# A change to a kernel

A Trainium2 kernel in raw Bass. Each change is traced through the code before it is run; then its result is given, and at the end why.

## The inputs

From the reference program:

~~~python
D_MODEL = 1024
BATCH = 1
SEQ = 256
DEPTH = 2
CHUNK = 64
N_MIXERS = 2
POOL_WINDOWS = (2, 4, 8, 16)
POOL_GROUPS = len(POOL_WINDOWS)
POOL_GW = D_MODEL // POOL_GROUPS
N_HEADS = 16
HEAD_DIM = D_MODEL // N_HEADS
LEFT_CHUNKS = 8
BAND_CHUNKS = LEFT_CHUNKS + 1
BAND = BAND_CHUNKS * CHUNK
REL_CLIP = 256
D_FF = 2816
CONV_W = 3
N_A = (DEPTH + 1) // 2
N_B = DEPTH // 2
EPS = 1e-6
DEPTH_2 = 1
RET_HEADS = 8
RET_DK = 64
RET_DV = 128
RET_CHUNK = 128
ROPE_BASE = 10000.0
SB_HEADS = 8
SB_DH = 64
SB_BLOCK = 128
PEER_HEADS = 8
N_KEYS = 128
N_EXPERTS = N_KEYS * N_KEYS
PEER_TOPK = 16
PEER_DKEY = 256
PEER_CHUNK = 128
RET_QK = RET_HEADS * RET_DK
RET_V = RET_HEADS * RET_DV
SB_W = SB_HEADS * SB_DH
IN_SIZES = (RET_QK, RET_QK, RET_V, RET_V, SB_W, SB_W, SB_W, D_MODEL, D_MODEL)
IN_WIDTH = sum(IN_SIZES)
_drawn_inputs = setup_inputs
def setup_inputs(seed=0):
    out = dict(first_inputs(seed))
    for name, value in second_inputs(seed + 1).items():
        if name != "x":
            out[name + "_2"] = value
    return out
def setup_inputs(seed=0):
    import zlib
    import numpy as np
    out = dict(_drawn_inputs(seed))
    spreads = {}
    factors = {'attn_q_norm': 8.0,
     'attn_k_norm': 8.0,
     'attn_rel_bias': 3.495,
     'ffn_conv_b': 3.16,
     'norm_attn_2': 3.824,
     'ret_q_norm_2': 7.126,
     'ret_k_norm_2': 7.228,
     'ret_group_norm_2': 20.917,
     'sb_q_norm_2': 32.76,
     'sb_k_norm_2': 30.467,
     'norm_ffn_2': 28.128}
    for name, (base, spread) in spreads.items():
        noise = np.random.default_rng([zlib.crc32(name.encode()), seed]).standard_normal(out[name].shape)
        drawn = base * np.exp(spread * noise) if base else spread * noise
        out[name] = __import__('jax').numpy.asarray(drawn.astype(out[name].dtype))
    for name, factor in factors.items():
        out[name] = (out[name] * factor).astype(out[name].dtype)
    return out
~~~

## The kernel

This version passes the check below. Parts that the changes do not touch are left out, as marked.

~~~python
import math
from contextlib import ExitStack
import numpy as np
import concourse.bass as bass
from concourse import mybir
F = mybir.dt.float32
R = mybir.dt.float32r
U32 = mybir.dt.uint32
B16 = mybir.dt.bfloat16
ALU = mybir.AluOpType
ACT = mybir.ActivationFunctionType
AX = mybir.AxisListType.X
T = 256
D = 1024
KD = D // 128
FF = 2816
JF = FF // 128
EPS = 1e-6
# ... lines 19 to 71 left out
ORDER = _order()
N_BLOCKS = len(ORDER)
AT = {name: b for b, name in enumerate(ORDER)}
ENTRY = [0, AT["gate0", 0], AT["qk", 0], AT["gate1", 0], AT["sqk", 0], AT["pq", 0]]
GAIN = ["mix_norm0", "ffn_norm0", "mix_norm1", "ffn_norm1", "norm_attn_2", "norm_ffn_2"]
SECOND = [b + 1 for b in ENTRY[1:]]
ATT, MIX, PQ, UP, WP = AT["qk", 0], AT["sqk", 0], AT["pq", 0], AT["u", 0], AT["w", 0]
NQUAD = T // 4
ROUTED = 42
# ... lines 81 to 88 stand in the diff
for _b in range(N_BLOCKS):
# ... lines 90 to 96 stand in the diff
    _made[high_on_pool(_b)] += 1
    HIGH.append((high_on_pool(_b), _made[high_on_pool(_b)]))
# ... lines 99 to 115 stand in the diff
    return 4 * meets_before(c)
# ... lines 117 to 124 left out
SPANS = ((0, 128), (128, 384))
TURN_SLOT = {27: 0, 42: 1}
def build(nc, wall, par, con, xt, rel, keys, out):
    ctx = ExitStack()
    with ctx:
        def sb(name, shape, dt=F, where=None):
            return (where or ctx).enter_context(nc.sbuf_tensor(name, shape, dt))
        def sem(name):
            return ctx.enter_context(nc.semaphore(name))
# ... lines 134 to 138 left out
        NHALF, ONEC = sb("NHALF", [128, 2, 8]), sb("ONEC", [128, 1])
        RN = sb("RN", [128, T])
        SM = [sb(f"SM{i}", [128, 2]) for i in range(3)]
        bank = [ctx.enter_context(nc.psum_tensor(f"ps{i}", [128, 512], F)) for i in range(8)]
# ... lines 143 to 146 left out
        def acc(m, first=0):
# ... lines 148 to 154 left out
        NR = [sb(f"NR{i}", [128, 8, 2, 8], F, early) for i in range(3)]
# ... lines 156 to 161 left out
            FH, FL = sb("FH", [128, 3, T], R, ph), sb("FL", [128, 3, T], R, ph)
        with ExitStack() as ph:
            B = sb("B", [128, 16, 384], F, ph)
            Q, K = sb("Q", [128, KD, T], F, ph), sb("K", [128, KD, T], F, ph)
            VN = sb("VN", [128, 2, D], F, ph)
            SS, PT = sb("SS", [128, 16, 384], F, ph), sb("PT", [128, 16, 384], F, ph)
            MX, NM, SE, RC = (sb(n, [128, 32], F, ph) for n in ("MX", "NM", "SE", "RC"))
            with ExitStack() as sub:
                ANAT, ASQ = (sb(n, [128, 2, 2, 512], F, sub) for n in ("ANAT", "ASQ"))
            AH, AL = sb("AH", [128, KD, T], R, ph), sb("AL", [128, KD, T], R, ph)
        with ExitStack() as ph:
# ... lines 173 to 177 left out
            DEC = sb("DEC", [128, 8, 384], F, ph)
# ... lines 179 to 181 left out
            SBH, SBL = sb("SBH", [128, 4, T], R, ph), sb("SBL", [128, 4, T], R, ph)
            ZS, LS, NS = (sb(n, [128, 2, 768], F, ph) for n in ("ZS", "LS", "NS"))
            RP = sb("RP", [128, 2, T], F, ph)
# ... lines 185 to 190 stand in the diff
        early.close()
        with ExitStack() as ph:
            IOTA = sb("IOTA", [128, 128], F, ph)[:, :]
# ... lines 194 to 234 left out
        s_const, s_bs, s_xb, s_pn, s_pm = (sem(n) for n in ("s_const", "s_bs", "s_xb", "s_pn", "s_pm"))
        s_v0, s_a1, s_v1, s_cv, s_silu, s_srn, s_v3, s_gh, s_gl = (sem(n) for n in (
            "s_v0", "s_a1", "s_v1", "s_cv", "s_silu", "s_srn", "s_v3", "s_gh", "s_gl"))
        s_ev, s_evn, s_hsum, s_hms, s_hpow, s_hinv, s_htr, s_hrt, s_hsel, s_hfin = (sem(n) for n in (
            "s_ev", "s_evn", "s_hsum", "s_hms", "s_hpow", "s_hinv", "s_htr", "s_hrt", "s_hsel", "s_hfin"))
        s_em, s_nsq, s_nq, s_nred, s_nms, s_npw, s_niv, s_nsc, s_nt, s_nev = (sem(n) for n in (
# ... lines 241 to 248 stand in the diff
        s_xin, s_xn, s_qt, s_pqk, s_scm, s_sc, s_route, s_gt, s_rtr = (sem(n) for n in (
            "s_xin", "s_xn", "s_qt", "s_pqk", "s_scm", "s_sc", "s_route", "s_gt", "s_rtr"))
        s_oh, s_pd, s_pp, s_bt, s_mm, s_mc, s_gel, s_tmg, s_xo = (sem(n) for n in (
            "s_oh", "s_pd", "s_pp", "s_bt", "s_mm", "s_mc", "s_gel", "s_tmg", "s_xo"))
        def wait_low(eng, b):
            pool_made, n = LOW[b]
            eng.wait_ge(s_lop if pool_made else s_lo, n)
        def low(eng, b):
            pool_made, n = HIGH[b]
            eng.wait_ge(s_hip if pool_made else s_hi, n)
            wh, wl = WH[:, b % NSPLIT, :], WL[:, b % NSPLIT, :]
            ins = eng.tensor_tensor(wl, RAW[:, b % NRAW, :], wh.bitcast(F), ALU.subtract)
            ins.then_inc(s_lop if LOW[b][0] else s_lo, 1)
# ... lines 262 to 299 left out
        def pool_program(pool):
            def power(r):
                pool.wait_ge(s_ms, r + 1)
                pool.tensor_tensor(SM[0][:, :], SM[1][:, :], NHALF[:, 0, 0:2], ALU.pow).then_inc(s_pw, 1)
            def group_power(g):
# ... lines 305 to 311 stand in the diff
                pool.wait_ge(s_blk, b - NSPLIT + 1)
# ... lines 313 to 319 stand in the diff
            at_b, at_s = PCOL["pool_b"], PCOL["pool_scale"]
# ... lines 321 to 325 left out
            def ffn(l):
                for j in range(JF):
                    q = JF * l + j
                    pool.wait_ge(s_silu, q + 1)
# ... lines 330 to 351 stand in the diff
                low_if_mine(b + 2)
                if high_on_pool(b + 2):
                    high(b + 2)
        def scalar_program(act):
            def high(b):
                act.wait_ge(d_raw[b % NRAW], 16 * (b // NRAW + 1))
                if b >= NSPLIT:
                    act.wait_ge(s_blk, b - NSPLIT + 1)
                act.activation(WH[:, b % NSPLIT, :], RAW[:, b % NRAW, :], ACT.Copy).then_inc(s_hi, 1)
            def enter(r):
                b0 = ENTRY[r]
# ... lines 363 to 462 left out
            def exps(m):
                act.wait_ge(s_neg, m + 1)
                for i, (lo, hi) in enumerate(SPANS):
                    for a in range(2):
                        c, h = 4 * m + 2 * i + a, 2 * m + a
                        act.activation(SS[:, h, lo:hi], SS[:, h, lo:hi], ACT.Exp, bias=NM[:, c:c + 1],
                                       accum_out=SE[:, c:c + 1]).then_inc(s_exp, 1)
            def weights_copied(m):
# ... lines 471 to 484 stand in the diff
                if n == 24:
# ... lines 486 to 522 stand in the diff
                    act.wait_ge(s_rtl, 2 * m - 2)
                act.activation(LS[:, m % 2, 0:512], bank[2][:, :], ACT.Copy).then_inc(s_uy, 1)
            def retention_centred(m):
                act.wait_ge(s_u3, m + 1)
                act.activation(LS[:, m % 2, 0:512], bank[3][:, :], ACT.Copy).then_inc(s_uc, 1)
            def retention_high(m):
                for a in range(2):
                    h = 2 * m + a
                    act.wait_ge(s_ug, h + 1)
                    act.activation(RTH[:, h, :], LS[:, m % 2, T * a:T * a + T], ACT.Copy).then_inc(s_rth, 1)
# ... lines 533 to 540 stand in the diff
                if n == 24:
# ... lines 542 to 559 stand in the diff
                        act.activation(RG[:, 4 * k:4 * k + 4, :], RG[:, 4 * k:4 * k + 4, :], ACT.Silu).then_inc(s_rgs, 1)
                if n in GATED_SLOT:
# ... lines 562 to 645 left out
        def tensor_program(pe):
            def mm(o, l, r, start, stop):
                return pe.matmul(o, l, r, start=start, stop=stop, skip_group_check=True)
# ... lines 649 to 664 left out
            def block(b, o, hi=HH, lo=HL, per_k=None, half=None, done_k=None):
                wait_low(pe, b)
                project(b, o, hi, lo, KD, 0, per_k, half, done_k).then_inc(s_blk, 1)
            def accumulate(b, hi, lo, first=False, free=None, at=0):
                wait_low(pe, b)
                wh, wl = WH[:, b % NSPLIT, :], WL[:, b % NSPLIT, :]
                for m in range(KD):
                    if free is not None and m % 2 == 0:
# ... lines 673 to 683 stand in the diff
                        ins.then_inc(s_blk, 1)
                    elif i:
                        ins.then_inc(s_acc, 1)
# ... lines 687 to 735 left out
            def ffn(l):
                base = JF * l
# ... lines 738 to 740 left out
                for j in range(1, JF):
                    if j >= 2:
                        pe.wait_ge(s_v3, base + j - 1)
                    block(AT[f"val{l}", j], bank[5 + 2 * (j % 2)][:, 0:T])
                    if j < JF - 1:
                        pe.wait_ge(s_v0, base + j)
                        block(AT[f"gate{l}", j + 1], bank[4 + 2 * ((j + 1) % 2)][:, 0:T])
# ... lines 748 to 759 stand in the diff
                    pe.wait_ge(s_nsq, 2 * g + 2)
                if g == 0:
                    pe.wait_ge(s_ms, 3)
                elif g == 4:
                    pe.wait_ge(s_rn, 3)
                for i in range(2):
                    for j in range(4):
                        ins = pe.transpose(bank[NTR_BANK[g][i]][:, c128(j)], nat[:, g % 2, j % 2, c128(2 * i + j // 2)], IDENT)
                    ins.then_inc(s_nt, 1)
# ... lines 769 to 776 left out
            def turn(m):
                pe.wait_ge(s_prob, 4 * m + 4)
                if m:
                    pe.wait_ge(s_pt, 2 * m)
                for a in range(2):
                    for i in range(3):
# ... lines 783 to 803 stand in the diff
                b = ATT + n
                if n < 16:
                    if n == 8:
                        pe.wait_ge(s_nsq, 2)
# ... lines 808 to 815 left out
                elif n < 30:
                    m = n - 24
# ... lines 818 to 829 stand in the diff
                    scores(SCO_SLOT[n])
                for m in PV_SLOT.get(n, ()):
# ... lines 832 to 834 left out
# ... lines 835 to 841 stand in the diff
                    mm(o[:, T:384], SK[r, m, 128:T], SQ[r, m, 128:T], True, True).then_inc(s_z, 1)
# ... lines 843 to 860 stand in the diff
                    ins = mm(o[r, 128:T], SV[:, 1, 64 * h:64 * h + 64], l2[:, T:384], False, True)
                ins.then_inc(s_zv, 1)
            def retention_scores(m):
                pe.wait_ge(s_nev, 16)
# ... lines 865 to 877 stand in the diff
                for a in range(2):
                    h, o, st = 2 * m + a, T * a, ZS[:, m % 2, 384 * a:384 * a + 384]
# ... lines 880 to 907 left out
            for n in range(71):
# ... lines 909 to 948 left out
                elif n < 70:
                    m = 5 if n == 69 else (n - 58) // 2
# ... lines 951 to 972 stand in the diff
                        retention_values(m)
                    elif u == 2:
# ... lines 975 to 1044 left out
        def vector_program(dve):
            def tt(o, a, b, op):
                return dve.tensor_tensor(o, a, b, op)
            def stt(o, a, s, b, op0, op1):
                return dve.scalar_tensor_tensor(out=o, in0=a, scalar=s, in1=b, op0=op0, op1=op1)
# ... lines 1050 to 1057 stand in the diff
                    tt(SQN[:, 0:2, :], SQN[:, 0:2, :], SQN[:, 2 * k:2 * k + 2, :], ALU.add).then_inc(s_sum, 1)
                dve.wait_ge(s_sum, 4 * r + 3)
                tt(SQN[:, 0, :], SQN[:, 0, :], SQN[:, 1, :], ALU.add).then_inc(s_sum, 1)
# ... lines 1061 to 1073 left out
            def enter(r):
                b0 = ENTRY[r]
# ... lines 1076 to 1079 left out
                for m in range(KD):
                    if r >= 2:
# ... lines 1082 to 1085 left out
                        tt(XT[:, m, :], XT[:, m, :], acc(m, 4 if r == 3 else 0), ALU.add).then_inc(s_x, 1)
                    elif r == 1:
                        dve.wait_ge(s_xb, m + 1)
                        dve.wait_ge(s_pm, m + 1)
                        stt(XT[:, m, :], bank[(4 + m) % 8][:, 0:T], par_col("pool_scale", m), XT[:, m, :], ALU.mult,
# ... lines 1091 to 1104 stand in the diff
                    norm_mean(0, bank[7])
                    low(dve, 1)
# ... lines 1107 to 1121 left out
            def ffn(l):
# ... lines 1123 to 1148 left out
                for j in range(1, JF - 1):
                    if j > 1:
                        low(dve, AT[f"val{l}", j] + 2)
                    conv(j)
# ... lines 1153 to 1164 stand in the diff
            def take(n, o, src):
                dve.wait_ge(s_blk, n + 1)
                tt(o, src[:, 0:T], RN[:, :], ALU.mult).then_inc(s_ev, 1)
            def group_mean(g, squares):
                dve.wait_ge(s_nsq, 2 * g + 2)
                rt, ms, y = (x[:, g] for x in NR)
                dve.tensor_reduce(y, squares[:, g % 2].rearrange("p t (h d) -> p t h d", d=64), AX, ALU.add).then_inc(s_nred, 1)
                dve.wait_ge(s_nred, g + 1)
                dve.wait_ge(s_em, 1 + g // 4)
                stt(ms, y, 1.0 / 64, EM[:, :].unsqueeze(2).to_broadcast([128, 2, 8]), ALU.mult, ALU.add).then_inc(s_nms, 1)
            def eps_of_x(r):
                dve.wait_ge(s_ms, r + 1)
                dve.tensor_scalar(EM[:, :], SM[1][:, :], EPS, None, ALU.mult).then_inc(s_em, 1)
            def group_root(g, factor=1.0):
                rt, ms, y = (x[:, g] for x in NR)
                dve.wait_ge(s_npw, g + 1)
                tt(y, rt, rt, ALU.mult).then_inc(s_niv, 1)
                dve.wait_ge(s_niv, 4 * g + 1)
                tt(y, y, ms, ALU.mult).then_inc(s_niv, 1)
                dve.wait_ge(s_niv, 4 * g + 2)
                dve.tensor_scalar(y, y, -0.5 * factor, 1.5 * factor, ALU.mult, ALU.add).then_inc(s_niv, 1)
                dve.wait_ge(s_niv, 4 * g + 3)
                tt(rt, rt, y, ALU.mult).then_inc(s_niv, 1)
                dve.wait_ge(s_niv, 4 * g + 4)
            def heads(ap):
                return ap.rearrange("p (h d) -> p h d", d=64)
            def group_scaled(g, nat, src):
                for t_ in range(2):
                    tt(heads(nat[:, g % 2, t_, :]), heads(src[t_]), NR[0][:, g, t_, :].unsqueeze(2).to_broadcast([128, 8, 64]),
                       ALU.mult).then_inc(s_nsc, 1)
            def biased(m):
                dve.wait_ge(s_mb, 2 * (m // 2) + 2)
                for a in range(2):
                    h, o = 2 * m + a, bank[SCO_BANK[a]]
                    dve.wait_ge(s_sco, h + 1)
                    for t_, (lo, hi) in enumerate(SPANS):
                        stt(SS[:, h, lo:hi], o[:, lo:hi], NR[0][:, 2 * (h // 8), t_, h % 8:h % 8 + 1], B[:, h, lo:hi], ALU.mult,
                            ALU.add).then_inc(s_bia, 1)
            def maxima(m):
                dve.wait_ge(s_bia, 4 * m + 4)
                for i, (lo, hi) in enumerate(SPANS):
                    c = 4 * m + 2 * i
# ... lines 1207 to 1263 stand in the diff
                dve.wait_ge(s_zn, m + 1)
                n2 = N.rearrange("p (a c) -> p a c", a=2)
                tt(n2, n2, NMASK[:, :].unsqueeze(1).to_broadcast([128, 2, 384]), ALU.mult).then_inc(s_zm, 1)
                stt(Z, Z, 0.0, L, ALU.min, ALU.subtract).then_inc(s_zs, 1)
            def stick_added(m):
                dve.wait_ge(s_zs, m + 1)
# ... lines 1270 to 1276 stand in the diff
                stt(l2, l2, -1.0, NMASK[:, :].unsqueeze(1).to_broadcast([128, 2, 384]), ALU.mult,
# ... lines 1278 to 1284 stand in the diff
                    c = PCOL[name]
# ... lines 1286 to 1288 left out
            def rotated(g, t_):
# ... lines 1290 to 1301 left out
                tt(o[:, :, 0:32], c[:, :, 0:32], s[:, :, 32:64], ALU.add).then_inc(s_rr, 1)
                tt(o[:, :, 32:64], c[:, :, 32:64], s[:, :, 0:32], ALU.add).then_inc(s_rr, 1)
# ... lines 1304 to 1310 stand in the diff
                tt(y, rt, rt, ALU.mult).then_inc(s_hinv, 1)
# ... lines 1312 to 1314 left out
                dve.tensor_scalar(y, y, -0.5, 1.5, ALU.mult, ALU.add).then_inc(s_hinv, 1)
                dve.wait_ge(s_hinv, 4 * m + 3)
                tt(rt, rt, y, ALU.mult).then_inc(s_hinv, 1)
            def value_normed(m):
                dve.wait_ge(s_hsel, m + 1)
                for a in range(2):
                    o = LS[:, m % 2, T * a:T * a + T]
                    stt(o, o, par_col("group_norm", 2 * m + a), bank[3][:, T * a:T * a + T], ALU.mult, ALU.mult).then_inc(s_hfin, 1)
# ... lines 1323 to 1331 stand in the diff
                for a in range(2):
                    y = LS[:, m % 2, T * a:T * a + T]
# ... lines 1334 to 1338 left out
            for n in range(3, 71):
                if n == 4:
                    tables()
                if n == 5:
                    norm_mean(4, bank[0])
# ... lines 1344 to 1351 stand in the diff
                        i = c - 28
# ... lines 1353 to 1379 left out
                if n in (7, 10):
# ... lines 1381 to 1403 stand in the diff
                        value_mean(m)
                        value_root(m)
                    elif u == 6:
                        dve.wait_ge(s_htr, m + 1)
# ... lines 1408 to 1414 stand in the diff
            def done(ins):
# ... lines 1416 to 1679 left out
~~~

## The check

Each version is built for the chip and then run in the instruction-level simulator with its race detector on. The run must end, and the outputs must be finite and agree with the reference within bounds. A version can fail by a data race, a semaphore race, a deadlock, NaN or inf, wrong values, a read of memory that it has not written, or a refusal by the build. The simulator fills memory that was never written with NaN and refuses most reads of bytes that still belong to an earlier tile.

## Change 1, to the kernel above

~~~diff
--- before.py
+++ after.py
@@ -81,8 +81,6 @@
 QUAD = [ROUTED + 13 * i // 10 for i in range(NQUAD)]
 QUAD_AT = {c: i for i, c in enumerate(QUAD)}
 def low_on_pool(b):
-    if b in SECOND:
-        return True
     return PQ + 5 <= b < UP + ROUTED + 2
 LOW = []
 _made = [0, 0]
@@ -90,7 +88,7 @@
     _made[low_on_pool(_b)] += 1
     LOW.append((low_on_pool(_b), _made[low_on_pool(_b)]))
 def high_on_pool(b):
-    return b in SECOND or UP + ROUTED + 4 <= b < WP
+    return b in SECOND or ATT + 5 <= b < ENTRY[3] or MIX + 5 <= b < ENTRY[5] or UP + ROUTED + 4 <= b < WP
 HIGH = []
 _made = [0, 0]
 for _b in range(N_BLOCKS):
@@ -99,17 +97,17 @@
 NAT_BANK = [(4, 5), (6, 7), (4, 5), (6, 7), (4, 5), (6, 7), (6, 7), (4, 5)]
 NAT_LAST = [3, 7, 11, 15, 3, 7, 15, 19]
 NTR_BANK = [(0, 1), (2, 3), (4, 5), (6, 7), (0, 1), (2, 3), (6, 7), (4, 5)]
-SCALED = {1: 0, 3: 1, 4: 2, 5: 3, 6: 4, 7: 5}
+SCALED = {1: 0, 3: 1, 4: 2, 5: 3}
 SPREAD = {1: 0, 3: 1, 4: 2, 5: 3}
 SCO_BANK = (2, 3)
 PTR_BANK = (0, 1)
-PV_BANK = [4, 5, 4, 5, 2, 3, 2, 3]
-Z_BANK = [(2, 3), (0, 1)] * 2
-ZV_BANK = [0, 1, 2, 3]
-SCO_SLOT = {11: 0, 12: 1, 14: 2, 15: 3, 19: 4, 20: 5, 22: 6, 23: 7}
+PV_BANK = [4, 5, 2, 3]
+Z_BANK = [(0, 1), (2, 3)] * 2
+SCO_SLOT = {12: 0, 13: 1, 15: 2, 16: 3, 19: 4, 20: 5, 22: 6, 23: 7}
 PV_SLOT = {20: (0, 1), 21: (2, 3), 24: (4, 5), 26: (6,), 27: (7,)}
-STICK_SLOT = {12: 0, 13: 1, 18: 2, 19: 3}
-GATED_SLOT = {38: 0, 39: 1, 44: 2, 49: 3}
+STICK_SLOT = {12: (0, 1), 21: (2, 3)}
+RETENTION = 31
+GATED_SLOT = {42: 0, 43: 1, 48: 2, 53: 3}
 RBR_SLOT = {57: 0, 58: 1, 60: 2, 62: 3, 64: 4, 66: 5, 68: 6, 69: 7}
 EXP_SLOT = {21: 0, 38: 1}
 def tokens_before(c):
@@ -185,6 +183,7 @@
             MH, ML = sb("MH", [128, 3, T], R, ph), sb("ML", [128, 3, T], R, ph)
             MS = [[sb(f"MS{k}{i}", [128, 2, 2], F, ph) for i in range(3)] for k in range(2)]
             MT = [sb(f"MT{k}", [2, T], F, ph) for k in range(2)]
+            EQ = sb("EQ", [128, 2, 8], F, ph)
             with ExitStack() as sub:
                 MNAT, MSQ = (sb(n, [128, 2, 2, 512], F, sub) for n in ("MNAT", "MSQ"))
             RTH, RTL = sb("RTH", [128, KD, T], R, ph), sb("RTL", [128, KD, T], R, ph)
@@ -241,8 +240,8 @@
             "s_em", "s_nsq", "s_nq", "s_nred", "s_nms", "s_npw", "s_niv", "s_nsc", "s_nt", "s_nev"))
         s_mb, s_sco, s_bia, s_max, s_neg, s_exp, s_rec, s_prob, s_ptr, s_pt, s_pv, s_ah, s_al = (sem(n) for n in (
             "s_mb", "s_sco", "s_bia", "s_max", "s_neg", "s_exp", "s_rec", "s_prob", "s_ptr", "s_pt", "s_pv", "s_ah", "s_al"))
-        s_z, s_zc, s_zl, s_zn, s_zm, s_zs, s_zt, s_za, s_ze, s_zw, s_zv, s_sbh, s_sbl = (sem(n) for n in (
-            "s_z", "s_zc", "s_zl", "s_zn", "s_zm", "s_zs", "s_zt", "s_za", "s_ze", "s_zw", "s_zv", "s_sbh", "s_sbl"))
+        s_z, s_zc, s_zb, s_zx, s_zl, s_zn, s_zm, s_zs, s_zt, s_za, s_ze, s_zw, s_zv, s_sbh, s_sbl = (sem(n) for n in (
+            "s_z", "s_zc", "s_zb", "s_zx", "s_zl", "s_zn", "s_zm", "s_zs", "s_zt", "s_za", "s_ze", "s_zw", "s_zv", "s_sbh", "s_sbl"))
         s_tab, s_rc, s_rs, s_rr, s_u1, s_ud, s_u2, s_uy, s_u3, s_uc, s_uq, s_ug, s_rth, s_rtl = (sem(n) for n in (
             "s_tab", "s_rc", "s_rs", "s_rr", "s_u1", "s_ud", "s_u2", "s_uy", "s_u3", "s_uc", "s_uq", "s_ug", "s_rth", "s_rtl"))
         s_rgs, s_gas, s_gbs, s_sbm, s_rp = (sem(n) for n in ("s_rgs", "s_gas", "s_gbs", "s_sbm", "s_rp"))
@@ -305,7 +304,7 @@
                 pool.wait_ge(s_nms, g + 1)
                 pool.tensor_tensor(NR[0][:, g], NR[1][:, g], NHALF[:, :, :], ALU.pow).then_inc(s_npw, 1)
             def low_if_mine(b):
-                if low_on_pool(b) and b not in SECOND:
+                if low_on_pool(b):
                     low(pool, b)
             def high(b):
                 pool.wait_ge(d_raw[b % NRAW], 16 * (b // NRAW + 1))
@@ -313,7 +312,6 @@
                 pool.tensor_copy(WH[:, b % NSPLIT, :], RAW[:, b % NRAW, :]).then_inc(s_hip, 1)
             def second(r):
                 high(ENTRY[r] + 1)
-                low(pool, ENTRY[r] + 1)
             pool.memset(NHALF[:, :, :], -0.5).then_inc(s_const, 1)
             pool.memset(ONEC[:, :], 1.0).then_inc(s_const, 1)
             pool.wait_ge(d_par, 16)
@@ -330,22 +328,30 @@
                     pool.tensor_tensor(FS[:, j % 2, :], FS[:, j % 2, :], RN[:, :], ALU.mult).then_inc(s_srn, 1)
             ffn(0)
             second(2)
-            power(2)
-            for g in range(4):
-                group_power(g)
+            for n in range(3, 30):
+                high(ATT + n + 2)
+                if n == 5:
+                    power(2)
+                if n in (5, 8, 13, 16):
+                    group_power({5: 0, 8: 1, 13: 2, 16: 3}[n])
             second(3)
             power(3)
             ffn(1)
             second(4)
-            power(4)
-            for g in range(4, 8):
-                group_power(g)
-            for m in range(4):
-                s = m % 2
-                pool.wait_ge(s_uc, m + 1)
-                pool.tensor_tensor(NS[:, s, 0:512], LS[:, s, 0:512], LS[:, s, 0:512], ALU.mult).then_inc(s_uq, 1)
-                pool.wait_ge(s_hms, m + 1)
-                pool.tensor_tensor(MS[s][0][:, :, :], MS[s][1][:, :, :], NHALF[:, :, 0:2], ALU.pow).then_inc(s_hpow, 1)
+            for n in range(3, 70):
+                high(MIX + n + 2)
+                if n == 5:
+                    power(4)
+                if n in (5, 8, 20):
+                    group_power({5: 4, 8: 5, 20: 7}[n])
+                for m in range(4):
+                    u, s = n - RETENTION - 5 * m, m % 2
+                    if u == 3:
+                        pool.wait_ge(s_uc, m + 1)
+                        pool.tensor_tensor(NS[:, s, 0:512], LS[:, s, 0:512], LS[:, s, 0:512], ALU.mult).then_inc(s_uq, 1)
+                    elif u == 5:
+                        pool.wait_ge(s_hms, m + 1)
+                        pool.tensor_tensor(MS[s][0][:, :, :], MS[s][1][:, :, :], NHALF[:, :, 0:2], ALU.pow).then_inc(s_hpow, 1)
             second(5)
             power(5)
             for b in range(PQ + 3, WP):
@@ -471,14 +477,20 @@
                 for a in range(2):
                     act.wait_ge(s_ptr, 2 * m + a + 1)
                     act.activation(PT[:, 2 * m + a, :], bank[PTR_BANK[a]][:, 0:384], ACT.Copy).then_inc(s_pt, 1)
+            def weights(m):
+                act.wait_ge(s_rec, m + 1)
+                for i, (lo, hi) in enumerate(SPANS):
+                    for a in range(2):
+                        c, h = 4 * m + 2 * i + a, 2 * m + a
+                        act.activation(SS[:, h, lo:hi], SS[:, h, lo:hi], ACT.Copy, scale=RC[:, c:c + 1]).then_inc(s_prob, 1)
             def values_high(m):
-                act.wait_ge(s_pv, m + 1)
-                act.activation(AH[:, m, :], bank[PV_BANK[m]][:, 0:T], ACT.Copy).then_inc(s_ah, 1)
+                act.wait_ge(s_pv, 2 * (m // 2) + 2)
+                act.activation(AH[:, m, :], bank[PV_BANK[m // 2]][:, T * (m % 2):T * (m % 2) + T], ACT.Copy).then_inc(s_ah, 1)
             for n in range(3, 31):
                 if n in (4, 8, 12, 16):
                     group_squares(n // 4 - 1, ASQ)
-                if n in (7, 11, 14, 19):
-                    g = {7: 0, 11: 1, 14: 2, 19: 3}[n]
+                if n in (7, 12, 14, 19):
+                    g = {7: 0, 12: 1, 14: 2, 19: 3}[n]
                     group_taken(g, (Q, K)[g % 2][:, 4 * (g // 2):4 * (g // 2) + 4, :], ("attn_q_norm", "attn_k_norm")[g % 2])
                 if n == 20:
                     natural(VN, 0, (4, 5), ATT + 19)
@@ -486,37 +498,42 @@
                     natural(VN, 1, (6, 7), ATT + 23)
                 if n - 4 in SCO_SLOT:
                     weights_copied(SCO_SLOT[n - 4])
-                high(ATT + n + 2)
+                if not high_on_pool(ATT + n + 2):
+                    high(ATT + n + 2)
                 if n in (4, 12):
                     group_copied(n // 4 - 1)
+                for m in PV_SLOT.get(n - 1, ()):
+                    values_high(m)
+                if n - 2 in SCO_SLOT:
+                    weights(SCO_SLOT[n - 2])
                 if n - 1 in SCO_SLOT:
                     exps(SCO_SLOT[n - 1])
-                for m in PV_SLOT.get(n - 1, ()):
-                    values_high(m)
             enter(3)
             ffn(1)
             enter(4)
             def stick_copied(m):
+                if m >= 2:
+                    act.wait_ge(s_zv, m - 1)
                 for a in range(2):
                     act.wait_ge(s_z, 2 * m + a + 1)
-                    if m >= 2:
-                        act.wait_ge(s_zv, m - 1)
                     act.activation(ZS[:, m % 2, 384 * a:384 * a + 384], bank[Z_BANK[m][a]][:, 0:384], ACT.Copy,
                                    scale=0.125).then_inc(s_zc, 1)
-            def stick_softplus(m):
-                Z, L = ZS[:, m % 2, :], LS[:, m % 2, :]
+            def stick_abs(m):
                 act.wait_ge(s_zc, 2 * m + 2)
-                act.activation(L, Z, ACT.Abs).then_inc(s_zl, 1)
-                act.wait_ge(s_zl, 3 * m + 1)
-                act.activation(L, L, ACT.Exp, scale=-1.0).then_inc(s_zl, 1)
-                act.wait_ge(s_zl, 3 * m + 2)
-                act.activation(L, L, ACT.Ln, bias=ONEC[:, :]).then_inc(s_zl, 1)
+                act.activation(LS[:, m % 2, :], ZS[:, m % 2, :], ACT.Abs).then_inc(s_zb, 1)
+            def stick_softplus(two):
+                for m in two:
+                    act.wait_ge(s_zb, m + 1)
+                    act.activation(LS[:, m % 2, :], LS[:, m % 2, :], ACT.Exp, scale=-1.0).then_inc(s_zx, 1)
+                for m in two:
+                    act.wait_ge(s_zx, m + 1)
+                    act.activation(LS[:, m % 2, :], LS[:, m % 2, :], ACT.Ln, bias=ONEC[:, :]).then_inc(s_zl, 1)
             def stick_exp(m):
                 act.wait_ge(s_za, 2 * m + 2)
                 act.activation(LS[:, m % 2, :], ZS[:, m % 2, :], ACT.Exp).then_inc(s_ze, 1)
             def stick_high(m):
                 act.wait_ge(s_zv, m + 1)
-                act.activation(SBH[:, m, :], bank[ZV_BANK[m]][:, 0:T], ACT.Copy).then_inc(s_sbh, 1)
+                act.activation(SBH[:, m, :], bank[Z_BANK[m][0]][:, 0:T], ACT.Copy).then_inc(s_sbh, 1)
             def retention_copied(m):
                 act.wait_ge(s_u2, m + 1)
                 if m >= 2:
@@ -533,8 +550,8 @@
             for n in range(3, 71):
                 if n in (4, 8, 16, 20):
                     group_squares({4: 4, 8: 5, 16: 6, 20: 7}[n], MSQ)
-                if n in (8, 11, 19, 23):
-                    g = {8: 4, 11: 5, 19: 6, 23: 7}[n]
+                if n in (9, 12, 19, 23):
+                    g = {9: 4, 12: 5, 19: 6, 23: 7}[n]
                     group_taken(g, (SQ, SK, RQ, RK)[g - 4], ("sb_q_norm", "sb_k_norm", None, None)[g - 4])
                 if n == 12:
                     natural(SV, 0, (4, 5), MIX + 11)
@@ -542,18 +559,27 @@
                     natural(RV, 0, (6, 7), MIX + 23)
                 if n == 28:
                     natural(RV, 1, (4, 5), MIX + 27)
-                high(MIX + n + 2)
+                if not high_on_pool(MIX + n + 2):
+                    high(MIX + n + 2)
                 if n - 1 in STICK_SLOT:
-                    stick_copied(STICK_SLOT[n - 1])
-                    stick_softplus(STICK_SLOT[n - 1])
-                if n - 4 in STICK_SLOT:
-                    stick_exp(STICK_SLOT[n - 4])
+                    for m in STICK_SLOT[n - 1]:
+                        stick_copied(m)
+                    for m in STICK_SLOT[n - 1]:
+                        stick_abs(m)
+                if n - 2 in STICK_SLOT:
+                    stick_softplus(STICK_SLOT[n - 2])
                 if n - 6 in STICK_SLOT:
-                    stick_high(STICK_SLOT[n - 6])
-                if n >= 29 and (n - 29) % 5 == 0 and n <= 44:
-                    retention_copied((n - 29) // 5)
-                if n >= 30 and (n - 30) % 5 == 0 and n <= 45:
-                    retention_centred((n - 30) // 5)
+                    for m in STICK_SLOT[n - 6]:
+                        stick_exp(m)
+                if n - 9 in STICK_SLOT:
+                    for m in STICK_SLOT[n - 9]:
+                        stick_high(m)
+                for m in range(4):
+                    u = n - RETENTION - 5 * m
+                    if u == 2:
+                        retention_copied(m)
+                    elif u == 3:
+                        retention_centred(m)
                 if n == 36:
                     act.wait_ge(s_ev, 8)
                     for k in range(2):
@@ -673,11 +699,14 @@
                         free(m // 2)
                     ins = mm3(acc(m, at), wh[:, c128(m)], wl[:, c128(m)], hi, lo, first and m % 2 == 0, False)
                 ins.then_inc(s_blk, 1)
-            def accumulate_last(b, ops, first=0):
+            def accumulate_last(b, ops, made, first=0):
                 wait_low(pe, b)
-                wait_low(pe, b + 1)
+                pe.wait_ge(*made[0])
                 for i, m0, n in ((0, 0, 4), (1, 0, 2), (0, 4, 2), (1, 2, 2), (0, 6, 2), (1, 4, 2), (1, 6, 2)):
                     s = (b + i) % NSPLIT
+                    if i and m0 == 0:
+                        wait_low(pe, b + 1)
+                        pe.wait_ge(*made[1])
                     for m in range(m0, m0 + n):
                         ins = mm3(acc(m, first), WH[:, s, c128(m)], WL[:, s, c128(m)], *ops[i], False, i == 1)
                     if m == 7:
@@ -748,12 +777,14 @@
                     if j < JF - 2:
                         out_block(j - 1)
                 out_block(JF - 3)
-                pe.wait_ge(s_gl, base + JF)
-                accumulate_last(AT[f"out{l}", JF - 2],
-                                [(FH[:, j % 3, :], FL[:, j % 3, :]) for j in (JF - 2, JF - 1)])
+                accumulate_last(AT[f"out{l}", JF - 2], [(FH[:, j % 3, :], FL[:, j % 3, :]) for j in (JF - 2, JF - 1)],
+                                [(s_gl, base + j + 1) for j in (JF - 2, JF - 1)])
             ffn(0)
             def group_turned(g, nat):
-                if g % 2 or g >= 4:
+                if g >= 6:
+                    pe.wait_ge(s_rr, 4 * (g - 6) + 4)
+                    pe.wait_ge(s_nsq, 2 * g + 2)
+                elif g in SCALED:
                     pe.wait_ge(s_nsc, 2 * SCALED[g] + 2)
                 else:
                     pe.wait_ge(s_nq, g + 2)
@@ -783,21 +814,19 @@
                         ins = pe.transpose(bank[PTR_BANK[a]][:, c128(i)], SS[:, 2 * m + a, c128(i)], IDENT)
                     ins.then_inc(s_ptr, 1)
             def values(m):
-                o = bank[PV_BANK[m]]
+                o, c = bank[PV_BANK[m // 2]], T * (m % 2)
                 pe.wait_ge(s_pt, 2 * m + 2)
                 pe.wait_ge(s_evn, 2 if m < 4 else 4)
-                if m in (4, 5):
+                if m >= 4:
                     pe.wait_ge(s_bia, 32)
-                elif m >= 2:
-                    pe.wait_ge(s_al, m - 1)
                 for a in range(2):
                     h, r = 2 * m + a, head_rows(a)
-                    mm(o[r, 0:T], VN[:, 0, 64 * h:64 * h + 64], PT[:, h, 0:T], True, False)
-                    ins = mm(o[r, 128:T], VN[:, 1, 64 * h:64 * h + 64], PT[:, h, T:384], False, True)
+                    mm(o[r, c:c + T], VN[:, 0, 64 * h:64 * h + 64], PT[:, h, 0:T], True, False)
+                    ins = mm(o[r, c + 128:c + T], VN[:, 1, 64 * h:64 * h + 64], PT[:, h, T:384], False, True)
                 ins.then_inc(s_pv, 1)
             def free_for_wo(k):
                 if k < 2:
-                    pe.wait_ge(s_al, k + 3)
+                    pe.wait_ge(s_al, 2 * k + 2)
                 else:
                     pe.wait_ge(s_evn, 4)
             for n in range(31):
@@ -818,12 +847,11 @@
                     pe.wait_ge(s_al, m + 1)
                     accumulate(b, AH[:, m, :], AL[:, m, :], m == 0, free_for_wo if m == 0 else None, 4)
                 else:
-                    pe.wait_ge(s_al, 8)
-                    accumulate_last(b, [(AH[:, m, :], AL[:, m, :]) for m in (6, 7)], 4)
+                    accumulate_last(b, [(AH[:, m, :], AL[:, m, :]) for m in (6, 7)], [(s_al, 7), (s_al, 8)], 4)
                 if n == 4:
                     norm_sum(2, bank[0])
-                if n in (6, 10, 13, 18):
-                    group_turned({6: 0, 10: 1, 13: 2, 18: 3}[n], ANAT)
+                if n in (6, 11, 13, 18):
+                    group_turned({6: 0, 11: 1, 13: 2, 18: 3}[n], ANAT)
                 if n - 3 in SCO_SLOT:
                     turn(SCO_SLOT[n - 3])
                 if n in SCO_SLOT:
@@ -835,7 +863,7 @@
             def stick_scores(m):
                 pe.wait_ge(s_nev, 12)
                 if m >= 2:
-                    pe.wait_ge(*((s_za, 4) if m == 2 else (s_sbl, 2)))
+                    pe.wait_ge(s_sbl, m - 1)
                 for a in range(2):
                     o, r = bank[Z_BANK[m][a]], head_rows(a)
                     mm(o[:, 0:T], SK[r, m, 0:128], SQ[r, m, :], True, True)
@@ -843,18 +871,15 @@
             def stick_later(m):
                 pe.wait_ge(d_mid, 112)
                 pe.wait_ge(s_zm, m + 1)
-                if m:
-                    pe.wait_ge(s_za, 2 * m)
-                for a in range(2):
-                    o, n2 = bank[2 + a], NS[:, m % 2, 384 * a:384 * a + 384]
+                for a in range(2):
+                    o, n2 = bank[Z_BANK[m][a]], NS[:, m % 2, 384 * a:384 * a + 384]
                     mm(o[:, 0:T], TRI[:, :], n2[:, 0:T], True, False)
                     mm(o[:, 128:T], ONES[:, :], n2[:, T:384], False, False)
                     mm(o[:, T:384], TRI[:, :], n2[:, T:384], False, True).then_inc(s_zt, 1)
             def stick_values(m):
                 pe.wait_ge(s_zw, m + 1)
                 pe.wait_ge(s_evn, 6)
-                pe.wait_ge(*((s_zc, 4) if m < 2 else (s_za, 8)))
-                o = bank[ZV_BANK[m]]
+                o = bank[Z_BANK[m][0]]
                 for a in range(2):
                     h, r, l2 = 2 * m + a, head_rows(a), LS[:, m % 2, 384 * a:384 * a + 384]
                     mm(o[r, 0:T], SV[:, 0, 64 * h:64 * h + 64], l2[:, 0:T], True, False)
@@ -865,13 +890,13 @@
                 if m == 0:
                     pe.wait_ge(s_sbl, 4)
                 else:
-                    pe.wait_ge(s_ud, 2 * m)
+                    pe.wait_ge(s_ud, 4 * m)
                 for a in range(2):
                     o, r = bank[a], head_rows(a)
                     mm(o[:, 0:T], RK[r, m, 0:128], RQ[r, m, :], True, True)
                     mm(o[:, T:384], RK[r, m, 128:T], RQ[r, m, 128:T], True, True).then_inc(s_u1, 1)
             def retention_values(m):
-                pe.wait_ge(s_ud, 2 * m + 2)
+                pe.wait_ge(s_ud, 4 * m + 4)
                 pe.wait_ge(s_evn, 8 if m < 2 else 10)
                 if m:
                     pe.wait_ge(s_uy, m)
@@ -951,22 +976,23 @@
                     pe.wait_ge(s_gl, 2 * JF + m + 1)
                     accumulate(b, MH[:, m % 3, :], ML[:, m % 3, :], m == 0)
                 else:
-                    pe.wait_ge(s_gl, 2 * JF + 8)
-                    accumulate_last(b, [(MH[:, m % 3, :], ML[:, m % 3, :]) for m in (6, 7)])
+                    accumulate_last(b, [(MH[:, m % 3, :], ML[:, m % 3, :]) for m in (6, 7)],
+                                    [(s_gl, 2 * JF + 7), (s_gl, 2 * JF + 8)])
                 if n == 4:
                     norm_sum(4, bank[0])
                 if n == 5:
                     norm_spread(4, bank[1])
-                if n in (7, 10, 18, 22):
-                    group_turned({7: 4, 10: 5, 18: 6, 22: 7}[n], MNAT)
-                if n - 5 in STICK_SLOT:
-                    stick_values(STICK_SLOT[n - 5])
-                if n in STICK_SLOT:
-                    stick_scores(STICK_SLOT[n])
-                if n - 3 in STICK_SLOT:
-                    stick_later(STICK_SLOT[n - 3])
+                if n in (8, 11, 18, 22):
+                    group_turned({8: 4, 11: 5, 18: 6, 22: 7}[n], MNAT)
+                for m in STICK_SLOT.get(n, ()):
+                    stick_scores(m)
+                for s in (4, 5):
+                    if n - s in STICK_SLOT:
+                        stick_later(STICK_SLOT[n - s][s - 4])
+                for m in STICK_SLOT.get(n - 8, ()):
+                    stick_values(m)
                 for m in range(4):
-                    u = n - 27 - 5 * m
+                    u = n - RETENTION - 5 * m
                     if u == 0:
                         retention_scores(m)
                     elif u == 1:
@@ -1050,8 +1076,10 @@
             def low_if_mine(b):
                 if not low_on_pool(b):
                     low(dve, b)
-            def squares_added(r):
+            def squares_added(r, b=None):
                 for k in range(1, 4):
+                    if b and k == 2:
+                        low(dve, b)
                     dve.wait_ge(s_sq, 8 * r + 2 * k + 2)
                     if k > 1:
                         dve.wait_ge(s_sum, 4 * r + k - 1)
@@ -1091,14 +1119,15 @@
                             ALU.add).then_inc(s_x, 1)
                     if m:
                         x_low(m - 1)
-                    if r in (2, 4) and m == 5:
-                        low(dve, b0 + 2)
+                    if r in (2, 4) and m in (3, 5):
+                        low(dve, b0 + (m - 1) // 2)
                 x_low(KD - 1)
                 if r in (2, 4):
                     low(dve, b0 + 3)
-                    squares_added(r)
-                    low(dve, b0 + 4)
+                    squares_added(r, b0 + 4)
                     return
+                if r:
+                    low(dve, b0 + 1)
                 squares_added(r)
                 if r == 0:
                     low(dve, 0)
@@ -1153,12 +1182,14 @@
                     low(dve, AT[f"gate{l}", j + 1] + 2)
                     product(j)
                     gate(j + 1)
-                    low(dve, AT[f"gate{l}", j + 1] + 3)
+                    if j < JF - 2:
+                        low(dve, AT[f"gate{l}", j + 1] + 3)
                     product_low(j)
                 conv(JF - 1)
-                low(dve, AT[f"out{l}", JF - 1])
+                low(dve, AT[f"out{l}", JF - 2])
                 product(JF - 1)
                 product_low(JF - 1)
+                low(dve, AT[f"out{l}", JF - 1])
                 low(dve, AT[f"out{l}", JF - 1] + 1)
             ffn(0)
             enter(2)
@@ -1207,57 +1238,49 @@
                     dve.tensor_reduce(MX[:, c:c + 2], SS[:, 2 * m:2 * m + 2, lo:hi], AX, ALU.max).then_inc(s_max, 1)
                 dve.wait_ge(s_max, 2 * m + 2)
                 dve.tensor_scalar(NM[:, 4 * m:4 * m + 4], MX[:, 4 * m:4 * m + 4], -1.0, None, ALU.mult).then_inc(s_neg, 1)
-            def weights(m):
+            def reciprocals(m):
                 dve.wait_ge(s_exp, 4 * m + 4)
                 dve.reciprocal(RC[:, 4 * m:4 * m + 4], SE[:, 4 * m:4 * m + 4]).then_inc(s_rec, 1)
-                dve.wait_ge(s_rec, m + 1)
-                for i, (lo, hi) in enumerate(SPANS):
-                    for a in range(2):
-                        c, h = 4 * m + 2 * i + a, 2 * m + a
-                        dve.tensor_scalar(SS[:, h, lo:hi], SS[:, h, lo:hi], RC[:, c:c + 1], None,
-                                          ALU.mult).then_inc(s_prob, 1)
             def values_low(m):
                 dve.wait_ge(s_ah, m + 1)
-                tt(AL[:, m, :], bank[PV_BANK[m]][:, 0:T], AH[:, m, :].bitcast(F), ALU.subtract).then_inc(s_al, 1)
+                tt(AL[:, m, :], bank[PV_BANK[m // 2]][:, T * (m % 2):T * (m % 2) + T], AH[:, m, :].bitcast(F), ALU.subtract).then_inc(s_al, 1)
             def natural_banks(g):
                 return [bank[i][:, :] for i in NAT_BANK[g]]
             for n in range(3, 31):
+                if n - 1 in SCO_SLOT:
+                    biased(SCO_SLOT[n - 1])
+                    maxima(SCO_SLOT[n - 1])
+                if n - 2 in SCO_SLOT:
+                    reciprocals(SCO_SLOT[n - 2])
                 if n == 5:
                     norm_mean(2, bank[0])
                     eps_of_x(2)
-                if n in (8, 16):
-                    group_mean(n // 4 - 1, ASQ)
+                if n in (5, 8, 13, 16):
+                    group_mean({5: 0, 8: 1, 13: 2, 16: 3}[n], ASQ)
+                for m in PV_SLOT.get(n - 1, ()):
+                    values_low(m)
                 low_if_mine(ATT + n + 2)
-                if n in (5, 13):
-                    group_mean((n - 5) // 4, ASQ)
                 if n == 6:
                     norm_root(2)
                 if n in (7, 15):
                     group_root((n - 7) // 4, 0.125)
-                if n in (6, 9, 17, 20):
-                    g = {6: 0, 9: 1, 17: 2, 20: 3}[n]
+                if n in (6, 9, 18, 20):
+                    g = {6: 0, 9: 1, 18: 2, 20: 3}[n]
                     dve.wait_ge(d_rel[g], 16)
                     dve.memset(B[0:64, 4 * g:4 * g + 4, 64:128], -1e30).then_inc(s_mb, 1)
                     dve.memset(B[0:64, 4 * g:4 * g + 4, 320:384], -1e30).then_inc(s_mb, 1)
-                if n - 1 in SCO_SLOT:
-                    biased(SCO_SLOT[n - 1])
-                    maxima(SCO_SLOT[n - 1])
-                if n - 2 in SCO_SLOT:
-                    weights(SCO_SLOT[n - 2])
                 if n in (10, 17):
                     g = 1 if n == 10 else 3
                     group_root(g)
                     if g == 3:
                         dve.wait_ge(s_nt, 4)
                     group_scaled(g, ANAT, natural_banks(g))
-                for m in PV_SLOT.get(n - 1, ()):
-                    values_low(m)
             enter(3)
             ffn(1)
             enter(4)
             def stick_terms(m):
                 Z, L, N = ZS[:, m % 2, :], LS[:, m % 2, :], NS[:, m % 2, :]
-                dve.wait_ge(s_zl, 3 * m + 3)
+                dve.wait_ge(s_zl, m + 1)
                 if m >= 2:
                     dve.wait_ge(s_zv, m - 1)
                 stt(N, Z, 0.0, L, ALU.max, ALU.add).then_inc(s_zn, 1)
@@ -1270,7 +1293,7 @@
                 for a in range(2):
                     z = ZS[:, m % 2, 384 * a:384 * a + 384]
                     dve.wait_ge(s_zt, 2 * m + a + 1)
-                    tt(z, z, bank[2 + a][:, 0:384], ALU.add).then_inc(s_za, 1)
+                    tt(z, z, bank[Z_BANK[m][a]][:, 0:384], ALU.add).then_inc(s_za, 1)
             def stick_weights(m):
                 l2 = LS[:, m % 2, :].rearrange("p (a c) -> p a c", a=2)
                 dve.wait_ge(s_ze, m + 1)
@@ -1278,7 +1301,7 @@
                     ALU.mult).then_inc(s_zw, 1)
             def stick_low(m):
                 dve.wait_ge(s_sbh, m + 1)
-                tt(SBL[:, m, :], bank[ZV_BANK[m]][:, 0:T], SBH[:, m, :].bitcast(F), ALU.subtract).then_inc(s_sbl, 1)
+                tt(SBL[:, m, :], bank[Z_BANK[m][0]][:, 0:T], SBH[:, m, :].bitcast(F), ALU.subtract).then_inc(s_sbl, 1)
             def tables():
                 dve.wait_ge(d_mid, 112)
                 for i, name in enumerate(("ret_q_norm", "ret_k_norm")):
@@ -1304,7 +1327,7 @@
             def value_mean(m):
                 dve.wait_ge(s_hsum, m + 1)
                 sums = bank[7][:, 0:4].rearrange("p (k c) -> p k c", k=2)
-                dve.tensor_scalar(MS[m % 2][1][:, :, :], sums, 1.0 / 128, EPS, ALU.mult, ALU.add).then_inc(s_hms, 1)
+                stt(MS[m % 2][1][:, :, :], sums, 1.0 / 128, EQ[:, :, 2 * m:2 * m + 2], ALU.mult, ALU.add).then_inc(s_hms, 1)
             def value_root(m):
                 rt, ms, y = (x[:, :, :] for x in MS[m % 2])
                 dve.wait_ge(s_hpow, m + 1)
@@ -1323,9 +1346,11 @@
             def retention_decayed(m):
                 dve.wait_ge(d_dec[m], 16)
                 for a in range(2):
-                    dve.wait_ge(s_u1, 2 * m + a + 1)
-                    tt(ZS[:, m % 2, 384 * a:384 * a + 384], bank[a][:, 0:384], DEC[:, 2 * m + a, :],
-                       ALU.mult).then_inc(s_ud, 1)
+                    h = 2 * m + a
+                    dve.wait_ge(s_u1, h + 1)
+                    for t_, lo, hi in ((0, 0, T), (1, T, 384)):
+                        stt(ZS[:, m % 2, 384 * a + lo:384 * a + hi], bank[a][:, lo:hi], NR[0][:, 7, t_, h:h + 1],
+                            DEC[:, h, lo:hi], ALU.mult, ALU.mult).then_inc(s_ud, 1)
             def retention_gated(m):
                 dve.wait_ge(s_rgs, 2)
                 dve.wait_ge(s_hfin, 2 * m + 2)
@@ -1344,8 +1369,11 @@
                     eps_of_x(4)
                 if n in (8, 16, 20):
                     group_mean({8: 5, 16: 6, 20: 7}[n], MSQ)
-                if n - 4 in STICK_SLOT:
-                    stick_added(STICK_SLOT[n - 4])
+                if n in (16, 17, 20, 21):
+                    rotated(6 + (n >= 20), n % 4)
+                for s in (5, 6):
+                    if n - s in STICK_SLOT:
+                        stick_added(STICK_SLOT[n - s][s - 5])
                 for c in (n - 1,):
                     b = MIX + c
                     if 28 <= c < 52:
@@ -1381,23 +1409,22 @@
                     g = 4 + n // 10
                     group_root(g)
                     group_scaled(g, MNAT, natural_banks(g))
-                if n in (16, 17, 20, 21):
-                    rotated(6 + (n >= 20), n % 4)
-                if n in (18, 22):
-                    g = 6 + (n - 18) // 4
-                    group_root(g)
-                    dve.wait_ge(s_rr, 4 * (g - 6) + 4)
-                    group_scaled(g, MNAT, [MNAT[:, g % 2, t_, :] for t_ in range(2)])
-                if n - 2 in STICK_SLOT:
-                    stick_terms(STICK_SLOT[n - 2])
-                if n - 5 in STICK_SLOT:
-                    stick_weights(STICK_SLOT[n - 5])
-                if n - 6 in STICK_SLOT:
-                    stick_low(STICK_SLOT[n - 6])
-                if n in GATED_SLOT and n < 39:
+                if n == 18:
+                    dve.wait_ge(s_nms, 7)
+                    dve.tensor_scalar(EQ[:, :, :], NR[1][:, 6], EPS, None, ALU.mult).then_inc(s_em, 1)
+                if n == 23:
+                    group_root(7)
+                for s in (3, 4):
+                    if n - s in STICK_SLOT:
+                        stick_terms(STICK_SLOT[n - s][s - 3])
+                for m in STICK_SLOT.get(n - 7, ()):
+                    stick_weights(m)
+                for m in STICK_SLOT.get(n - 9, ()):
+                    stick_low(m)
+                if n in GATED_SLOT and n < 43:
                     retention_gated(GATED_SLOT[n])
                 for m in range(4):
-                    u = n - 27 - 5 * m
+                    u = n - RETENTION - 5 * m
                     if u == 1:
                         retention_decayed(m)
                     elif u == 5:
@@ -1408,7 +1435,7 @@
                         dve.tensor_copy(MT[m % 2][:, :], bank[7][0:2, T:2 * T]).then_inc(s_hrt, 1)
                     elif u == 7:
                         value_normed(m)
-                if n in GATED_SLOT and n >= 39:
+                if n in GATED_SLOT and n >= 43:
                     retention_gated(GATED_SLOT[n])
             enter(5)
             nr = 0
~~~

### Trace

1. The diff, in order.
- `low_on_pool` loses SECOND, so those lows move to DVE. `high_on_pool` gains `ATT+5..ENTRY[3]-1` and `MIX+5..ENTRY[5]-1`. This touches WH, WL, s_hi, s_hip, s_lo, s_lop.
- Slot tables: SCALED loses groups 6 and 7. PV_BANK becomes four banks. Z_BANK is reused for later sums and values. SCO, STICK, GATED and RETENTION slots move.
- New EQ [128,2,8]; new semaphores s_zb, s_zx.
- Pool: highs and `group_power` calls interleaved by n; group powers in the mixer are now 4, 5, 7.
- ACT: new `weights`, `values_high` on half banks, stick functions split in pairs, retention at `n - RETENTION - 5m`.
- PE: `accumulate_last` takes per-operand waits. `group_turned` waits s_rr for g >= 6. `values`, `free_for_wo`, stick and retention waits change.
- DVE: lows re-placed, `reciprocals`, `values_low`, EQ formed at n=18, `group_root(7)` at n=23, `retention_decayed` scales by NR[0][:,7], `value_mean` adds EQ.

2. Highs. Pool's first loop makes `high(ATT+n+2)` for n=3..29, that is ATT+5..ATT+31. PE's `range(31)` with a paired last trip uses ATT..ATT+31, so ENTRY[3]=ATT+32. ACT at n=30 makes ATT+32, which is not Pool's. The second loop, n=3..69, makes MIX+5..MIX+71, and ACT at n=70 makes MIX+72. HIGH's counts ascend with blocks on each engine. Closed by `if not high_on_pool(...)`.

3. Are lows still made in block order on DVE? For r in (2,4), m=3 gives b0+1, m=5 gives b0+2, then b0+3, and b0+4 inside `squares_added`. For odd r, b0+1 follows the x loop. In the ffn with JF=22, the printed PE loop gives the tail order val20, gate21, val21, out19, out20, out21. The trip j=20 makes val20+2=val21 and gate21+2=out19, and skips the +3. The tail then makes out20, out21, out21+1. The order holds.

4. `accumulate_last`: first operand waits (s_gl, base+21), second (s_gl, base+22), the second before its first use (`if i and m0 == 0`). For AH the waits are (s_al,7) and (s_al,8), matching one increment per m in `values_low`. Closed by those counts.

5. Attention weights. ACT `weights(m)` waits s_rec m+1, which DVE gives at slot+2 after `s_exp >= 4m+4`, produced by ACT at slot+1. ACT ran the `exps` that `weights` of n-2 needs in the trip before, so no cycle forms. s_prob still counts 4 per m, as `turn` waits.

6. PV pairs. m=0,1 write bank 4 and m=2,3 write bank 5, after s_evn >= 2. m>=4 write banks 2 and 3, after s_bia >= 32. A start on m=1 clears bank 4's bits but not m=0's finished data, as the Trainium skill's PSUM page describes. `values_high(6)` at ACT n=27 waits s_pv >= 8, given by `values(7)` at PE n=27, whose s_pt >= 16 comes from `weights_copied(7)`, earlier in the same ACT trip. No cycle. `free_for_wo` waits s_al 2 and 4, the last readers of banks 4 and 5.

7. Does the shared bank bring ACT and DVE together? After `values_high(0)`, DVE may read bank 4 columns 0:256 in `values_low(0)` while ACT reads columns 256:512 in `values_high(1)`. Nothing orders these two reads. The Trainium skill's PSUM page says even read against read on one bank and quadrant collides on the chip. Whether the simulator's detector flags two reads is not shown. This stays a possible fault, dependent on schedule.

8. Stick. `stick_scores(2)` writes banks 0,1 after s_sbl >= 1; `stick_scores(3)` writes 2,3 after s_sbl >= 2. `stick_later(m)` writes over its own score banks after s_zm m+1, which follows s_zn, s_zl, s_zx, s_zb and then `s_zc >= 2m+2`. `stick_values` writes after s_zw m+1, which follows s_ze and `s_za >= 2m+2`. The bank reuse closes.

9. Retention mathematics. Leaving the query unscaled gives a mean S'. The wanted root of S'/ms + eps, times ms^-0.5, equals the root of S' + eps*ms. EQ holds `NR[1][:,6] * EPS`, indexed by token half and head, and `value_mean` slices `2*m:2*m+2`. DVE writes it at n=18 after s_nms >= 7. The first `value_mean` comes at n=36 or later, behind s_hsum. s_ud now rises 4 per m, matching `4 * m + 4`.

10. Key norm: who raises s_npw for group 7? `group_power(g)` ends `NHALF[:, :, :], ALU.pow).then_inc(s_npw, 1)`, one per call. Attention calls g = 0,1,2,3 at n = 5,8,13,16, so s_npw reaches 4. The mixer calls `{5: 4, 8: 5, 20: 7}[n]`, giving 5, 6, 7. Before the change `for g in range(4, 8)` made 8.
DVE at n=23 runs `group_root(7)`, whose first wait is `dve.wait_ge(s_npw, g + 1)`, that is 8. The maximum is 7. The unchanged function has no translation for the skipped group 6.

11. Could another increment supply the eighth? The former eight calls match g+1 for g=0..7 exactly, and no other printed line raises s_npw. The s_niv waits disagree too. Roots now run for 0,1,2,3,4,5, each with four increments, so s_niv is 24. After group 7's first multiply it is 25, but the next wait asks `4 * g + 1` = 29. Even with an eighth power, DVE would stop there. Two independent counts therefore say the same.

12. Consequence. DVE stops in trip n=23, before `low(dve, ...)` of later blocks and before `stick_terms(2)`, due at n=24. PE stops at n=25 in `stick_later(2)`, whose s_zm only `stick_terms(2)` would supply. ACT stops at n=27 in `stick_exp(2)` on s_za, which DVE would give, and Pool's `high` waits on s_blk. The group 7 power itself needs s_nms >= 8, which `group_mean(7)` gives at n=20, so Pool finishes that call, and nothing more raises s_npw.

13. Is the DVE stop reached? The other waits before n=23 have suppliers. `rotated` for g=7 runs at n=20,21, and PE turns group 7 on `s_rr >= 8` and `s_nsq >= 16`. `stick_low(1)` at n=21 has `stick_values(1)` at PE n=20. The bodies in the left-out lines are not judged.

14. Weighing. The s_npw shortfall (7 against 8), backed by s_niv (25 against 29), holds on every schedule. The read-read meeting in banks 4 and 5 comes earlier in time, but only on some timings, and only if the detector counts two reads as a conflict. The forecast is a hang of DVE inside `group_root(7)`.

Verdict before the run: it deadlocks (chance of passing: 3 in 100).

### Result

The version failed with a data race.

~~~text
PsumBankConflict: PSUM bank conflict (core 0): DVE READ(ps4) and the earlier Activation READ(ps4) both use PSUM bank 4, partitions 0-31, and nothing orders them: the earlier instruction is Activation instruction #265 and engine DVE is only synchronized with Activation instructions through #264.
Prior Instruction I-2459 : ACT Activation wait:S[s_pv]>=2 out=[dt.float32r@AH_set+256:[[2048, 128], [1, 256]]] in=[dt.float32@ps4_set+256:[[512, 128], [1, 256]], 0, 1, 0] func=ActivationFunctionType.Copy  update:S[s_ah]++1
Current Instruction I-18268 : DVE TensorTensor wait:S[s_ah]>=1 out=[dt.float32r@AL_set:[[2048, 128], [1, 256]]] in=[dt.float32@ps4_set:[[512, 128], [1, 256]], dt.float32@AH_set:[[2048, 128], [1, 256]]] op=AluOpType.subtract  update:S[s_al]++1
~~~

## Trying a fix

Step 7 found it: in ps4, `values_low(0)` waits only s_ah>=1, while ACT #265, `values_high(1)`, reads the other half. Both halves' copies must precede either subtraction. Steps 10 and 11's s_npw and s_niv stops remain behind it; `group_root(7)` needs its call's ordinal.

~~~diff
--- before.py
+++ after.py
@@ -1209,13 +1209,14 @@
             def group_root(g, factor=1.0):
                 rt, ms, y = (x[:, g] for x in NR)
-                dve.wait_ge(s_npw, g + 1)
+                made = min(g, 6)
+                dve.wait_ge(s_npw, made + 1)
                 tt(y, rt, rt, ALU.mult).then_inc(s_niv, 1)
-                dve.wait_ge(s_niv, 4 * g + 1)
+                dve.wait_ge(s_niv, 4 * made + 1)
                 tt(y, y, ms, ALU.mult).then_inc(s_niv, 1)
-                dve.wait_ge(s_niv, 4 * g + 2)
+                dve.wait_ge(s_niv, 4 * made + 2)
                 dve.tensor_scalar(y, y, -0.5 * factor, 1.5 * factor, ALU.mult, ALU.add).then_inc(s_niv, 1)
-                dve.wait_ge(s_niv, 4 * g + 3)
+                dve.wait_ge(s_niv, 4 * made + 3)
                 tt(rt, rt, y, ALU.mult).then_inc(s_niv, 1)
-                dve.wait_ge(s_niv, 4 * g + 4)
+                dve.wait_ge(s_niv, 4 * made + 4)
             def heads(ap):
                 return ap.rearrange("p (h d) -> p h d", d=64)
@@ -1243,5 +1244,5 @@
                 dve.reciprocal(RC[:, 4 * m:4 * m + 4], SE[:, 4 * m:4 * m + 4]).then_inc(s_rec, 1)
             def values_low(m):
-                dve.wait_ge(s_ah, m + 1)
+                dve.wait_ge(s_ah, 2 * (m // 2) + 2)
                 tt(AL[:, m, :], bank[PV_BANK[m // 2]][:, T * (m % 2):T * (m % 2) + T], AH[:, m, :].bitcast(F), ALU.subtract).then_inc(s_al, 1)
             def natural_banks(g):
~~~

Both ACT reads of a shared bank now precede both DVE reads. For m=6 the wait is s_ah>=8, given at ACT n=28; `values(7)` at PE n=27 needs only s_al>=4, so no cycle forms. `group_root(7)` waits for 7 powers and for s_niv 25 to 28, which now exist. The main risk is the longer use of NR[0][:,7] in retention and left-out waits that may reuse its bytes or count old slots. Chance of passing: 66 in 100.

The patched version passed the check.

The pass confirms the two edits together: no unordered pair in `ps4` and no stop in `group_root(7)`. Neither edit was run alone, so the hang itself was never shown; nor was the patched version run on a chip. The new wait cures the conflict. The try's "must" is too strong: an order in which `values_high(1)` waits for `values_low(0)` would also keep the two engines apart in `ps4`. It gives up the overlap of `values_low` on the first half with `values_high` on the second, and keeps the shared banks. The forecast's remark on left-out waits was a guess.

## Why change 1 failed

The rule that decides the case is on the Trainium skill's PSUM page: two engines may not be in one bank and quadrant at once, reads against reads and disjoint columns included. Before the change each m of a neighbouring pair had its own bank (`PV_BANK = [4, 5, 4, 5, 2, 3, 2, 3]`), so between the two of a pair `s_ah >= m + 1` was enough.

The second fault's rule is that a count computed from an index is right only while the increments made up to that point add up to it; an index that is skipped leaves them short unless the count is changed too or the skipped increments are made elsewhere. `group_root` computed its counts from g, and the change dropped the power and the root of group 6; before it, all eight groups had both.

A chip is exposed to the first fault too: the page measures ScalarE read against VectorE read on one bank and quadrant as `PSUM_COLLISION`, with mostly wrong data when they overlap.

The trace in hindsight. Step 7 found the exact pair, `values_low(0)` against `values_high(1)` on bank 4, and then left it as "a possible fault, dependent on schedule". Step 14 ranked it below the hang for that reason. The assumption was that the detector might ignore two reads and that timing mattered. The check lists a race detector, and the message shows that it judges by missing semaphore order. The printed code already showed that order missing, and the page cited in step 7 counts read against read as a collision. Steps 7 and 14 name banks 4 and 5 only; with `PV_BANK = [4, 5, 2, 3]` the pairs m=4,5 and m=6,7 had the same missing order in banks 2 and 3. The reported pair belongs to the attention loop, which runs before the mixer's n=23, so it is met first.

Steps 10 and 11 count correctly: `s_npw` reaches 7 against a wait for 8, and `s_niv` 25 against 29. The patched version removes this second fault with `made = min(g, 6)`. The hang itself was not run.

To carry over. When a change packs two results into one PSUM bank and one engine reads them in turn while another follows, check that every access of the one engine is ordered, one way or the other, against every access of the other to the same bank and quadrant, not just to the same half. Two reads count. An unordered pair met earlier is reported before a certain hang later.
